# Two-layer trunk: retention and convolution mixer, cross-attention, gated feed-forward network

A Trainium2 kernel in Tile, and a series of changes to it. Each change is traced through the code, then its result is given.

The kernel first lists its work as steps and then `run` traces them in order, preparing the weights of up to `UNITS` units ahead of the step that uses them. The matrix weights and the activations that they multiply are split into F32R high and low parts, and TensorE adds three products of the parts in PSUM banks of the tag `mm`; attention uses banks of the tag `att`, in retention without the split, and token sums use the tag `nrm`. RMS scales come from `tok_sum`, which puts one number per token on the partitions, and `spread`, which lays these numbers along the columns on every partition. Most activations stay in SBUF as `blk` tiles (10 slots), temporaries as `t2` tiles (8 slots), and Tile orders all engines by the reads and writes of each tile. Convolution taps and rotary tables are background items that `run` places between steps.

## The inputs

The reference program's inputs, by name, type and shape:

~~~text
x: float32 [1, 256, 1024]
mem: float32 [1, 256, 1024]
positions: int32 [1, 256]
norm_mix_g: float32 [2, 1024]
w_in: float32 [2, 1024, 10240]
b_gate: float32 [2, 2048]
ret_gn_g: float32 [2, 2048]
w_ret_out: float32 [2, 2048, 1024]
conv_dw_w: float32 [2, 31, 1024]
conv_dw_b: float32 [2, 1024]
conv_ln_g: float32 [2, 1024]
conv_ln_b: float32 [2, 1024]
w_conv_out: float32 [2, 1024, 1024]
b_conv_out: float32 [2, 1024]
w_mix_out: float32 [2, 1024, 1024]
norm_xattn_g: float32 [2, 1024]
norm_mem_g: float32 [2, 1024]
w_xq: float32 [2, 1024, 1024]
w_xkv: float32 [2, 1024, 2048]
w_xo: float32 [2, 1024, 1024]
norm_ffn_g: float32 [2, 1024]
w_up: float32 [2, 1024, 5632]
ffn_dw_w: float32 [2, 3, 2816]
ffn_dw_b: float32 [2, 2816]
w_down: float32 [2, 2816, 1024]
norm_final_g: float32 [1024]
~~~

## The kernel

This version passes the check below.

~~~python
from contextlib import ExitStack
import concourse.bass as bass
import concourse.tile as tile
from concourse import mybir
from concourse._compat import with_exitstack
F32 = mybir.dt.float32
F32R = mybir.dt.float32r
I32 = mybir.dt.int32
AF = mybir.ActivationFunctionType
ALU = mybir.AluOpType
P = 128
D = 1024
KT = 8
N = 256
DEPTH = 2
HEADS = 4
TAPS = 31
FFN = 2816
FT = 22
CHUNK = 64
RMS_EPS = 1e-6
LN_EPS = 1e-5
MAGIC = 12582912.0
COLS = {}
_at = 0
for _n, _w in (("norm_mix_g", 8), ("b_gate", 16), ("ret_gn_g", 16), ("conv_dw_w", 8 * TAPS),
               ("conv_dw_b", 8), ("conv_ln_g", 8), ("conv_ln_b", 8), ("b_conv_out", 8),
               ("norm_xattn_g", 8), ("norm_mem_g", 8), ("norm_ffn_g", 8),
               ("ffn_dw_w", FT * 3), ("ffn_dw_b", FT)):
    COLS[_n] = (_at, _w)
    _at += _w
LAYER_COLS = _at
N_COLS = DEPTH * LAYER_COLS + 8
IN_CHUNKS = 40
Q0, K0, V0, G0, C0, S0 = 0, 4, 8, 16, 24, 32
RAWS = 3
UNITS = 5
BLOCKS = 10
CONV_END = 0
ROT_BY = 20
MEM_AT = 6
TEMPS = 8
NORM_AT = 2
def by_token(x):
    return x.rearrange("p k n -> p (k n)").rearrange("p (t d) -> p t d", t=2)
def urgent(fn):
    def wrapped(self, *args, **kwargs):
        with self.tc.high_priority():
            return fn(self, *args, **kwargs)
    return wrapped
class Trunk:
    def __init__(self, ctx, tc, io):
        self.tc, self.nc, self.io = tc, tc.nc, io
        pool = lambda name, bufs, **kw: ctx.enter_context(tc.tile_pool(name=name, bufs=bufs, **kw))
        self.cp = pool("const", 1)
        self.wp = pool("weights", 3)
        self.bp = pool("blocks", 1)
        self.sp = pool("small", 2)
        self.pp = pool("psum", 1, space=bass.MemoryType.PSUM)
        self.steps = []
        self.uid = 0
        self.raws = {}
        self.streaming = False
        self.planned = 0
        self.background = []
    def nm(self, s):
        self.uid += 1
        return f"{s}_{self.uid}"
    def block(self, dt=F32, tag="blk", bufs=BLOCKS):
        return self.bp.tile([P, KT, N], dt, name=self.nm(tag), tag=tag, bufs=bufs)
    def small(self, shape, tag, dt=F32, bufs=2):
        return self.sp.tile([P] + list(shape), dt, name=self.nm(tag), tag=tag, bufs=bufs)
    def temp(self, dt=F32):
        return self.sp.tile([P, 2, N], dt, name=self.nm("t2"), tag="t2", bufs=TEMPS)
    def bank(self, tag="mm", bufs=4):
        return self.pp.tile([P, 2, N], F32, name=self.nm(tag), tag=tag, bufs=bufs)
    def par(self, name, layer, j, w=1):
        at = COLS[name][0] + layer * LAYER_COLS + j
        return self.params[:, at:at + w]
    def step(self, fn, *units):
        self.steps.append((fn, units))
        self.planned += len(units)
    def pair(self, name, layer, c):
        src = self.io[name][layer, c]
        return (src, 0, KT, P), (src, 1024, KT, P)
    def token_pair(self, name, layer, c):
        src = self.io[name][layer, c]
        return (src, 0, 4, 256), (src, 1024, 4, 256)
    def fetch(self, src, parts=1):
        key = (src.tensor.name, src.offset)
        if key not in self.raws:
            raw = self.wp.tile([P, 2048], F32, name=self.nm("raw"), tag="raw", bufs=RAWS)
            n = src.shape[1] // parts
            for i in range(parts):
                self.nc.sync.dma_start(raw[:, i * n:i * n + n], src[:, i * n:i * n + n])
            self.raws[key] = raw
        return self.raws[key]
    def prepare(self, src, at, kt, cols):
        nc, n = self.nc, kt * cols
        raw = self.fetch(src)[:, at:at + n]
        hi = self.wp.tile([P, 1024], F32R, name=self.nm("whi"), tag="whi", bufs=UNITS)
        lo = self.wp.tile([P, 1024], F32R, name=self.nm("wlo"), tag="wlo", bufs=UNITS)
        nc.scalar.activation(hi[:, :n], raw, AF.Copy)
        nc.vector.tensor_tensor(lo[:, :n], raw, hi[:, :n].bitcast(F32), op=ALU.subtract)
        v = lambda t: t[:, :n].rearrange("p (k c) -> p k c", k=kt)
        return v(hi), v(lo)
    def run(self):
        units = [(i, u) for i, s in enumerate(self.steps) for u in s[1]]
        ready, nxt, done = {}, 0, 0
        for i, (fn, mine) in enumerate(self.steps):
            while self.streaming and nxt < len(units) and nxt < done + UNITS:
                c, u = units[nxt]
                ready.setdefault(c, []).append(self.prepare(*u))
                nxt += 1
            fn(*ready.pop(i, []))
            done += len(mine)
            for work in self.background if mine else ():
                items = work["items"]
                left = max(work["by"] - done, 0) // len(mine) + 1
                work["due"] = work["due"] + len(items) / left if items else 0.0
                while items and (work["due"] >= 1.0 or left == 1):
                    items.pop(0)()
                    work["due"] -= 1.0
    def spread_out(self, by):
        work = {"items": [], "by": by, "due": 0.0}
        self.background.append(work)
        return work
    def split(self, src, hi, lo):
        self.nc.scalar.activation(hi, src, AF.Copy)
        self.nc.vector.tensor_tensor(lo, src, hi.bitcast(F32), op=ALU.subtract)
    def feat(self, out, w, u, k0=0, first=True, last=True):
        (wh, wl), (uh, ul) = w, u
        kt = wh.shape[1]
        for k in range(kt):
            a, b = first and k == 0, last and k == kt - 1
            self.nc.tensor.matmul(out, wh[:, k, :], uh[:, k0 + k, :], start=a, stop=False)
            self.nc.tensor.matmul(out, wh[:, k, :], ul[:, k0 + k, :], start=False, stop=False)
            self.nc.tensor.matmul(out, wl[:, k, :], uh[:, k0 + k, :], start=False, stop=b)
    def tok(self, out, ws, t, u):
        uh, ul = u
        ts = slice(t * P, t * P + P)
        for k in range(KT):
            wh, wl = (x[:, k % 4, :] for x in ws[k // 4])
            self.nc.tensor.matmul(out, uh[:, k, ts], wh, start=k == 0, stop=False)
            self.nc.tensor.matmul(out, uh[:, k, ts], wl, start=False, stop=False)
            self.nc.tensor.matmul(out, ul[:, k, ts], wh, start=False, stop=k == KT - 1)
    def halves(self, x):
        t = self.temp()[:, 0, :]
        self.nc.vector.tensor_tensor(t, x[:, 0, :], x[:, 1, :], op=ALU.add)
        return t
    def tok_sum(self, parts):
        ps = self.bank("nrm", 1)
        for i in range(2):
            for j, t in enumerate(parts):
                self.nc.tensor.matmul(ps[:, 0, i:i + 1], t[:, i * P:i * P + P], self.ones[:, 0:1],
                                      start=j == 0, stop=j == len(parts) - 1)
        return ps
    def spread(self, pending):
        ps, col = pending
        for t in range(2):
            self.nc.tensor.matmul(ps[:, 1, t * P:t * P + P], col[:, t:t + 1].to_broadcast([P, P]), self.ident,
                                  start=True, stop=True)
        return ps[:, 1, :]
    def rsqrt(self, ps, eps):
        m, r = self.small([2], "rs_m"), self.small([2], "rs_r")
        self.nc.vector.tensor_scalar(m, ps[:, 0, 0:2], 1.0 / D, eps, op0=ALU.mult, op1=ALU.add)
        self.nc.gpsimd.tensor_tensor(r, m, self.mhalf, op=ALU.pow)
        return ps, r
    def ssq_add(self, k, n, h):
        nc, q = self.nc, self.temp()
        nc.scalar.activation(q[:, :n, :], h, AF.Square)
        last = self.gain == "final"
        if last and k >= 6:
            self.ssq += [q[:, i, :] for i in range(n)]
            return
        if k and n == 2:
            a = self.temp()
            nc.vector.tensor_tensor(a, self.ssq, q, op=ALU.add)
            q = a
        elif k:
            nc.vector.tensor_tensor(self.ssq[:, k % 2, :], self.ssq[:, k % 2, :], q[:, 0, :], op=ALU.add)
            q = self.ssq
        self.ssq = [self.halves(q)] if k + n == (6 if last else KT) else q
    def rms_scale(self):
        return self.rsqrt(self.tok_sum(self.ssq), RMS_EPS)
    def begin(self, gain=None):
        def fn():
            self.ssq, self.gain = None, gain
            if gain == "final":
                self.out = self.block()
            elif gain:
                self.early = self.block(F32R), self.block(F32R)
        self.step(fn)
    def gained(self, k, n):
        nc = self.nc
        if self.gain == "final":
            for i in range(k, k + n):
                at = DEPTH * LAYER_COLS + i
                nc.scalar.activation(self.out[:, i, :], self.h[:, i, :], AF.Copy, scale=self.params[:, at:at + 1])
        elif self.gain:
            t, pr = self.temp(), slice(k, k + n)
            for i in range(n):
                nc.vector.tensor_scalar(t[:, i, :], self.h[:, k + i, :], self.par(*self.gain, k + i), None,
                                        op0=ALU.mult)
            self.split(t[:, :n, :], self.early[0][:, pr, :], self.early[1][:, pr, :])
    def both(self, ps, w, u, midway=None):
        uh, ul = u
        for k in range(KT):
            if midway and k == KT // 2:
                midway()
            for f in range(2):
                (wh, wl), out = w[f], ps[:, f, :]
                a, b = k == 0 and f == 0, k == KT - 1
                mm = lambda x, y, a, b: self.nc.tensor.matmul(out, x[:, k, :], y[:, k, :], start=a, stop=b,
                                                              skip_group_check=True)
                mm(wh, uh, a, False)
                mm(wh, ul, False, False)
                mm(wl, uh, False, b)
    def each(self, ps, w, u, midway=None):
        for f in range(2):
            self.feat(ps[:, f, :], w[f], u)
            if midway and f == 0:
                midway()
    @urgent
    def scaled(self, ps):
        t = self.temp()
        self.nc.vector.tensor_tensor(t, ps, self.rstd.unsqueeze(1).to_broadcast([P, 2, N]), op=ALU.mult)
        return t
    def ahead(self, chunks, normalise):
        held = []
        def fn(*w, i, evac):
            ps = self.bank()
            held.append((ps, evac))
            midway = {1: self.scale_of_h, NORM_AT: normalise}.get(i)
            (self.each if i else self.both)(ps, w, self.early, midway)
            if i >= NORM_AT:
                for ps, evac in held:
                    evac(self.scaled(ps))
                held.clear()
        for i, (units, evac) in enumerate(chunks):
            self.step(lambda *w, i=i, evac=evac: fn(*w, i=i, evac=evac), *units)
    @urgent
    def scale_of_h(self):
        self.pending = self.rms_scale()
    @urgent
    def normalise(self, gname, layer, keep=False):
        r = self.spread(self.pending)
        if keep:
            self.rstd = self.small([N], "rstd", bufs=1)
            self.nc.scalar.activation(self.rstd, r, AF.Copy)
        return self.normed(self.h, r, gname, layer)
    def normed(self, h, rstd, gname, layer):
        nc = self.nc
        uh, ul = self.block(F32R), self.block(F32R)
        for j in range(KT // 2):
            u = self.temp()
            for i in range(2):
                k = 2 * j + i
                nc.vector.scalar_tensor_tensor(u[:, i, :], h[:, k, :], self.par(gname, layer, k),
                                               rstd, op0=ALU.mult, op1=ALU.mult)
            self.split(u, uh[:, 2 * j:2 * j + 2, :], ul[:, 2 * j:2 * j + 2, :])
        return uh, ul
    @urgent
    def residual(self, ps, k, n=2):
        h = self.h[:, k:k + n, :]
        self.nc.vector.tensor_tensor(h, ps, h, op=ALU.add)
        self.ssq_add(k, n, h)
        self.gained(k, n)
    def setup(self):
        nc, io = self.nc, self.io
        const = lambda shape, name, dt=F32: self.cp.tile([P] + shape, dt, name=name)
        self.ones = const([P], "ones")
        nc.vector.memset(self.ones, 1.0)
        self.mhalf = const([2], "mhalf")
        nc.vector.memset(self.mhalf, -0.5)
        warm = self.small([1], "warm", bufs=1)
        nc.scalar.activation(warm, self.ones[:, 0:1], AF.Square)
        self.params = const([N_COLS], "params")
        self.h = const([KT, N], "h")
        self.ident = const([P], "ident")
        self.decay = const([HEADS, 384], "decay")
        self.freq, self.pos = const([1], "freq"), const([N], "pos", I32)
        self.cos, self.sin = const([N], "cos"), const([N], "sin")
        first, second, third = (self.pair("w_in", 0, c)[0][0] for c in (C0 + 4, C0, C0 + 5))
        def x(j):
            nc.sync.dma_start(self.h[:, 2 * j:2 * j + 2, :], io["x"][:, 2 * j * N:(2 * j + 2) * N])
        nc.sync.dma_start(self.params[:, :KT], io["params"][:, :KT])
        x(0)
        self.fetch(first, 2)
        x(1)
        x(2)
        x(3)
        self.fetch(second)
        nc.sync.dma_start(self.ident, io["ident"])
        self.fetch(third)
        nc.sync.dma_start(self.params[:, KT:], io["params"][:, KT:])
        nc.sync.dma_start(self.freq, io["freq"])
        nc.sync.dma_start(self.pos, io["pos"].partition_broadcast(P))
        nc.sync.dma_start(self.decay, io["decay"])
        self.begin(("norm_mix_g", 0))
        def split_first():
            for k in range(0, KT, 2):
                self.gained(k, 2)
            self.streaming = True
        def squares():
            for k in range(0, KT, 2):
                self.ssq_add(k, 2, self.h[:, k:k + 2, :])
        self.step(split_first)
        self.step(squares)
    def rotary_tables(self):
        nc, V = self.nc, self.nc.vector
        room = self.block()
        ang, lo, acc, r, f, g, r2, f2 = (room[:, i, :] for i in range(8))
        hi_r = self.small([N], "ang_h", F32R, bufs=1)
        hi = hi_r.bitcast(F32)
        def first():
            V.tensor_copy(f, self.pos)
            V.tensor_scalar(ang, f, self.freq, None, op0=ALU.mult)
            V.tensor_copy(hi_r, ang)
            V.tensor_tensor(lo, ang, hi, op=ALU.subtract)
            V.memset(acc, 0.0)
        def frac(f, r):
            V.tensor_scalar(r, f, MAGIC, MAGIC, op0=ALU.add, op1=ALU.subtract)
            V.tensor_tensor(f, f, r, op=ALU.subtract)
        def product(part, c, most, f, r):
            if most * c < 0.25:
                V.scalar_tensor_tensor(acc, part, c, acc, op0=ALU.mult, op1=ALU.add)
                return
            V.tensor_scalar(r, part, c, MAGIC, op0=ALU.mult, op1=ALU.add)
            V.tensor_scalar(r, r, MAGIC, None, op0=ALU.subtract)
            V.scalar_tensor_tensor(f, part, c, r, op0=ALU.mult, op1=ALU.subtract)
            if most * c >= 2.0 ** 22:
                frac(f, r)
            V.tensor_tensor(acc, acc, f, op=ALU.add)
        def waves():
            V.tensor_scalar(g, acc, 0.25, None, op0=ALU.add)
            frac(acc, r)
            frac(g, r2)
        def tables():
            nc.scalar.activation(self.sin, acc, AF.Sin, scale=TWO_PI)
            nc.scalar.activation(self.cos, g, AF.Sin, scale=TWO_PI)
        pieces = [first]
        for c in TURNS:
            pieces.append(lambda c=c: product(hi, c, 2.0 ** 31, f, r))
            pieces.append(lambda c=c: product(lo, c, 2.0 ** 19, f2, r2))
        return pieces + [waves, tables]
    def memory(self, layer):
        nc = self.nc
        m = self.block()
        nc.sync.dma_start(m, self.io["mem"])
        mine, self.gain = self.ssq, None
        for k in range(0, KT, 2):
            self.ssq_add(k, 2, m[:, k:k + 2, :])
        r = self.spread(self.rms_scale())
        self.ssq = mine
        self.mem = self.normed(m, r, "norm_mem_g", layer)
        self.xk = self.block(F32R), self.block(F32R)
        self.xv = self.block(F32R), self.block(F32R)
    def mem_k(self, layer, c, midway=None):
        def fn(*w):
            ps, pr = self.bank(), slice(2 * c, 2 * c + 2)
            self.each(ps, w, self.mem, midway)
            self.split(ps, self.xk[0][:, pr, :], self.xk[1][:, pr, :])
        self.step(fn, *self.pair("w_xkv", layer, c))
    def mem_v(self, layer, c):
        def fn(*w):
            ps = self.bank()
            for t in range(2):
                self.tok(ps[:, t, :], w, t, self.mem)
            at = slice(c * 256, c * 256 + 256)
            self.split(ps, *(by_token(x)[:, :, at] for x in self.xv))
        self.step(fn, *self.token_pair("w_xkv", layer, 4 + c))
    def mixer(self, layer):
        nc, io, L = self.nc, self.io, layer
        X = {}
        X["taps"] = self.spread_out(0)
        def alloc_conv():
            X["c"], X["cc"] = self.block(), self.block()
        def start():
            X["u"] = self.normalise("norm_mix_g", L, keep=True)
        def in_step(c, evac):
            def fn(*w):
                ps = self.bank()
                for f in range(2):
                    self.feat(ps[:, f, :], w[f], X["u"])
                evac(ps)
            self.step(fn, *self.pair("w_in", L, c))
        def tap0(k):
            nc.scalar.activation(X["cc"][:, k, :], X["c"][:, k, :], AF.Identity,
                                 scale=self.par("conv_dw_w", L, k * TAPS + TAPS - 1),
                                 bias=self.par("conv_dw_b", L, k))
        def tap(k0, s):
            m = N - s
            t = self.small([4, N], "prod", bufs=2)
            for i in range(4):
                k = k0 + i
                nc.scalar.activation(t[:, i, :m], X["c"][:, k, :m], AF.Copy,
                                     scale=self.par("conv_dw_w", L, k * TAPS + TAPS - 1 - s))
            cc = X["cc"][:, k0:k0 + 4, s:]
            nc.vector.tensor_tensor(cc, cc, t[:, :, :m], op=ALU.add)
        def ev_b(ps):
            X["sb"] = self.temp()
            nc.scalar.activation(X["sb"], ps, AF.Sigmoid)
        def ev_a(ps, j):
            nc.vector.tensor_tensor(X["c"][:, 2 * j:2 * j + 2, :], ps, X["sb"], op=ALU.mult)
            tap0(2 * j)
            tap0(2 * j + 1)
            if j % 2:
                for s in range(1, TAPS):
                    X["taps"]["items"].append(lambda s=s: tap(2 * j - 2, s))
        self.step(alloc_conv)
        if L == 0:
            by = self.planned + ROT_BY
            self.step(lambda: self.spread_out(by)["items"].extend(self.rotary_tables()))
        in_b = lambda j: in_step(C0 + 4 + j, ev_b)
        in_a = lambda j: in_step(C0 + j, lambda ps: ev_a(ps, j))
        ahead = [(self.pair("w_in", L, C0 + 4 * (i % 2 == 0) + i // 2),
                  ev_b if i % 2 == 0 else lambda ps, j=i // 2: ev_a(ps, j)) for i in range(4)]
        self.ahead(ahead, start)
        for j in range(2, 4):
            in_b(j)
            in_a(j)
        def rot(ps, out):
            a, b = self.temp(), self.temp()
            bc = lambda t: t.unsqueeze(1).to_broadcast([P, 2, N])
            nc.vector.tensor_tensor(a, ps, bc(self.cos), op=ALU.mult)
            nc.vector.tensor_tensor(b, ps, bc(self.sin), op=ALU.mult)
            nc.vector.tensor_tensor(out[:, 0, :], a[:, 0, :], b[:, 1, :], op=ALU.subtract)
            nc.vector.tensor_tensor(out[:, 1, :], a[:, 1, :], b[:, 0, :], op=ALU.add)
        def scores(h):
            ps = self.bank("att", 3).rearrange("p t n -> p (t n)")
            q, k = X["q", h], X["k", h]
            for t in range(2):
                nc.tensor.matmul(ps[:, 0:256], k[:, t, 0:128], q[:, t, :], start=t == 0, stop=t == 1)
            for t in range(2):
                nc.tensor.matmul(ps[:, 256:384], k[:, t, 128:256], q[:, t, 128:256],
                                 start=t == 0, stop=t == 1)
            X["s", h] = self.small([384], "sm")
            nc.vector.tensor_tensor(X["s", h], ps[:, 0:384], self.decay[:, h, :], op=ALU.mult)
        def attend(h):
            s, v = X["s", h], X["v", h]
            for n in range(2):
                ps = self.bank("att", 3).rearrange("p t n -> p (t n)")
                nc.tensor.matmul(ps, s[:, n * P:n * P + P], v[:, 0, :], start=True, stop=n == 0)
                if n == 1:
                    nc.tensor.matmul(ps, s[:, 256:384], v[:, 1, :], start=False, stop=True)
                bs = self.small([6], "bs")
                nc.vector.bn_stats(bs, ps)
                mv = self.small([2], "mv")
                nc.vector.bn_aggr(mv, bs)
                ve = self.small([1], "ve")
                nc.vector.tensor_scalar(ve, mv[:, 1:2], LN_EPS, None, op0=ALU.add)
                rs = self.small([1], "rs")
                nc.gpsimd.tensor_tensor(rs, ve, self.mhalf[:, 0:1], op=ALU.pow)
                nm = self.small([1], "nmr")
                nc.vector.tensor_scalar(nm, mv[:, 0:1], rs, -1.0, op0=ALU.mult, op1=ALU.mult)
                o = self.temp().rearrange("p t n -> p (t n)")
                nc.scalar.activation(o, ps, AF.Identity, scale=rs, bias=nm)
                X["o", h, n] = o
        def gate(h):
            pt = [self.bank("att", 3) for _ in range(2)]
            for n in range(2):
                for f in range(4):
                    nc.tensor.transpose(pt[f // 2][:, f % 2, n * P:n * P + P],
                                        X["o", h, n][:, f * P:f * P + P], self.ident)
            hi, lo = X["y"]
            b, r = h // 2, (h % 2) * 4
            for j in range(2):
                y = self.temp()
                for i in range(2):
                    f = 2 * j + i
                    nc.vector.scalar_tensor_tensor(y[:, i, :], pt[j][:, i, :],
                                                   self.par("ret_gn_g", L, 4 * h + f),
                                                   X["g", h][:, f, :], op0=ALU.mult, op1=ALU.mult)
                self.split(y, hi[b][:, r + 2 * j:r + 2 * j + 2, :], lo[b][:, r + 2 * j:r + 2 * j + 2, :])
        def v_step(h, j):
            def fn(*w):
                ps = self.bank()
                for t in range(2):
                    self.tok(ps[:, t, :], w, t, X["u"])
                if j == 0:
                    X["v", h] = self.small([2, 512], "v", bufs=1)
                nc.scalar.activation(X["v", h][:, :, j * 256:(j + 1) * 256], ps, AF.Copy)
            self.step(fn, *self.token_pair("w_in", L, V0 + 2 * h + j))
        def ev_g(h, j):
            def fn(ps):
                if j == 0:
                    X["g", h] = self.small([4, N], "g", bufs=1)
                nc.scalar.activation(X["g", h][:, 2 * j:2 * j + 2, :], ps, AF.Silu)
            return fn
        def ev_qk(nm, h):
            def fn(ps):
                X[nm, h] = self.small([2, N], nm, bufs=1)
                rot(ps, X[nm, h])
            return fn
        def alloc_y():
            X["y"] = ([self.block(F32R), self.block(F32R)], [self.block(F32R), self.block(F32R)])
        self.step(alloc_y)
        q = lambda h: in_step(Q0 + h, ev_qk("q", h))
        k = lambda h: in_step(K0 + h, ev_qk("k", h))
        g = lambda h: [in_step(G0 + 2 * h + j, ev_g(h, j)) for j in range(2)]
        do = lambda f, h: self.step(lambda: f(h))
        v_step(0, 0)
        v_step(0, 1)
        q(0)
        k(0)
        g(0)
        do(scores, 0)
        for h in range(1, HEADS):
            q(h)
            do(attend, 0) if h == 1 else None
            k(h)
            v_step(h, 0)
            do(gate, h - 1) if h > 1 else None
            v_step(h, 1)
            do(gate, 0) if h == 1 else None
            do(scores, h)
            g(h)
            do(attend, h)
        def alloc_gates():
            X["gt"] = (self.block(), self.block())
        self.step(alloc_gates)
        for j in range(8):
            def ev(ps, j=j):
                for i in range(2):
                    k = 2 * j + i
                    nc.scalar.activation(X["gt"][k // 8][:, k % 8, :], ps[:, i, :], AF.Sigmoid,
                                         bias=self.par("b_gate", L, k))
            in_step(S0 + j, ev)
            if j == 1:
                do(gate, 3)
        def conv_end():
            X["taps"]["by"] = self.planned - 1
            self.step(lambda: conv_norm())
        def alloc_m():
            X["m"] = self.block()
        self.step(alloc_m)
        for f in range(KT):
            def fn(*w, f=f):
                if f % 2 == 0:
                    X["ps"] = self.bank()
                hi, lo = X["y"]
                out = X["ps"][:, f % 2, :]
                for b in range(2):
                    self.feat(out, w[b], (hi[b], lo[b]), first=b == 0, last=b == 1)
                if f % 2:
                    pr = slice(f - 1, f + 1)
                    nc.vector.tensor_tensor(X["m"][:, pr, :], X["ps"], X["gt"][0][:, pr, :], op=ALU.mult)
            self.step(fn, *self.pair("w_ret_out", L, f))
            if f == MEM_AT:
                self.step(lambda: self.memory(L))
            if f == CONV_END:
                conv_end()
        def pair_sum(b):
            x, y = (self.small([4, N], "prod", bufs=2) for _ in range(2))
            nc.vector.tensor_tensor(x, b[:, 0:4, :], b[:, 4:8, :], op=ALU.add)
            nc.vector.tensor_tensor(y[:, 0:2, :], x[:, 0:2, :], x[:, 2:4, :], op=ALU.add)
            return self.tok_sum([self.halves(y)])
        def conv_norm():
            cc, sq = X["cc"], X["c"]
            ps = pair_sum(cc)
            mu = self.small([2], "mu")
            nc.scalar.activation(mu, ps[:, 0, 0:2], AF.Copy, scale=1.0 / D)
            bc = lambda t: t.unsqueeze(1).to_broadcast([P, KT, N])
            nc.vector.tensor_tensor(cc, cc, bc(self.spread((ps, mu))), op=ALU.subtract)
            nc.scalar.activation(sq, cc, AF.Square)
            r = self.spread(self.rsqrt(pair_sum(sq), LN_EPS))
            nc.vector.tensor_tensor(cc, cc, bc(r), op=ALU.mult)
            for k in range(KT):
                nc.scalar.activation(cc[:, k, :], cc[:, k, :], AF.Silu,
                                     scale=self.par("conv_ln_g", L, k),
                                     bias=self.par("conv_ln_b", L, k))
            X["z"] = self.block(F32R), self.block(F32R)
            self.split(cc, *X["z"])
        def alloc_mm():
            X["mm"] = self.block(F32R), self.block(F32R)
        self.step(alloc_mm)
        for j in range(4):
            def fn(*w, j=j):
                ps = self.bank()
                for f in range(2):
                    self.feat(ps[:, f, :], w[f], X["z"])
                t = self.temp()
                for f in range(2):
                    k = 2 * j + f
                    nc.vector.scalar_tensor_tensor(t[:, f, :], ps[:, f, :], self.par("b_conv_out", L, k),
                                                   X["gt"][1][:, k, :], op0=ALU.add, op1=ALU.mult)
                pr = slice(2 * j, 2 * j + 2)
                m = X["m"][:, pr, :]
                nc.vector.tensor_tensor(m, m, t, op=ALU.add)
                self.split(m, X["mm"][0][:, pr, :], X["mm"][1][:, pr, :])
            self.step(fn, *self.pair("w_conv_out", L, j))
        self.mem_k(L, 0)
        self.begin()
        for j in range(4):
            def fn(*w, j=j):
                ps = self.bank()
                self.each(ps, w, X["mm"])
                self.residual(ps, 2 * j)
            self.step(fn, *self.pair("w_mix_out", L, j))
    def cross(self, layer):
        nc, io, L = self.nc, self.io, layer
        X = {}
        def start():
            X["u"] = self.normalise("norm_xattn_g", L)
            X["o"] = self.block(F32R), self.block(F32R)
        self.mem_k(L, 1, self.scale_of_h)
        self.mem_k(L, 2, start)
        self.mem_k(L, 3)
        def q_step(h):
            def fn(*w):
                ps = self.bank()
                for f in range(2):
                    self.feat(ps[:, f, :], w[f], X["u"])
                X["q", h] = self.temp(F32R), self.temp(F32R)
                self.split(ps, *X["q", h])
            self.step(fn, *self.pair("w_xq", L, h))
        def three(out, a, b, first, last):
            self.nc.tensor.matmul(out, a[0], b[0], start=first, stop=False)
            self.nc.tensor.matmul(out, a[0], b[1], start=False, stop=False)
            self.nc.tensor.matmul(out, a[1], b[0], start=False, stop=last)
        def scores(h):
            ps = self.bank("att", 3)
            for t in range(2):
                for k in range(2):
                    three(ps[:, t, :], [x[:, k, t * P:t * P + P] for x in X["q", h]],
                          [x[:, 2 * h + k, :] for x in self.xk], k == 0, k == 1)
            mx = self.small([2], "mx")
            nc.vector.tensor_reduce(mx, ps, op=ALU.max, axis=mybir.AxisListType.X)
            nb = self.small([2], "nb")
            nc.vector.tensor_scalar(nb, mx, -0.0625, None, op0=ALU.mult)
            p = self.temp()
            sm = self.small([2], "smx")
            for t in range(2):
                nc.scalar.activation(p[:, t, :], ps[:, t, :], AF.Exp, scale=0.0625,
                                     bias=nb[:, t:t + 1], accum_out=sm[:, t:t + 1])
            rc = self.small([2], "rc")
            nc.vector.reciprocal(rc, sm)
            for t in range(2):
                nc.vector.tensor_scalar(p[:, t, :], p[:, t, :], rc[:, t:t + 1], None, op0=ALU.mult)
            X["p", h] = p
        def turn(h):
            pt = self.bank("att", 3)
            for t in range(2):
                for m in range(2):
                    nc.tensor.transpose(pt[:, m, t * P:t * P + P], X["p", h][:, t, m * P:m * P + P], self.ident)
            X["p", h] = self.temp(F32R), self.temp(F32R)
            self.split(pt, *X["p", h])
        def attend(h):
            s = X["p", h]
            ps = self.bank("att", 3)
            for f in range(2):
                at = slice(h * 256 + f * P, h * 256 + f * P + P)
                for m in range(2):
                    three(ps[:, f, :], [by_token(x)[:, m, at] for x in self.xv], [x[:, m, :] for x in s],
                          m == 0, m == 1)
            self.split(ps, X["o"][0][:, 2 * h:2 * h + 2, :], X["o"][1][:, 2 * h:2 * h + 2, :])
        do = lambda f, h: self.step(lambda: f(h))
        q_step(0)
        q_step(1)
        do(scores, 0)
        q_step(2)
        do(scores, 1)
        q_step(3)
        do(scores, 2)
        self.mem_v(L, 0)
        do(turn, 0)
        do(scores, 3)
        self.mem_v(L, 1)
        do(attend, 0)
        do(turn, 1)
        self.mem_v(L, 2)
        do(attend, 1)
        do(turn, 2)
        self.mem_v(L, 3)
        do(turn, 3)
        do(attend, 2)
        do(attend, 3)
        self.begin(("norm_ffn_g", L))
        for j in range(4):
            def fn(*w, j=j):
                ps = self.bank()
                (self.each if j else self.both)(ps, w, X["o"])
                self.residual(ps, 2 * j)
            self.step(fn, *self.pair("w_xo", L, j))
    def ffn(self, layer):
        nc, io, L = self.nc, self.io, layer
        X = {}
        def start():
            X["u"] = self.normalise("norm_ffn_g", L, keep=True)
            X["a"] = [(self.block(F32R), self.block(F32R)) for _ in range(3)]
        ahead = []
        for j in range(FT // 2):
            def up(w):
                ps = self.bank()
                for f in range(2):
                    self.feat(ps[:, f, :], w[f], X["u"])
                return ps
            def gate(ps, j):
                if j < 2:
                    x = ps
                else:
                    x = self.temp()
                    nc.scalar.activation(x, ps, AF.Copy)
                g = self.temp()
                wt = lambda k, i: self.par("ffn_dw_w", L, 3 * k + i)
                for f in range(2):
                    k = 2 * j + f
                    nc.scalar.activation(g[:, f, :], x[:, f, :], AF.Identity, scale=wt(k, 2),
                                         bias=self.par("ffn_dw_b", L, k))
                for s in (1, 2):
                    for f in range(2):
                        k = 2 * j + f
                        nc.vector.scalar_tensor_tensor(g[:, f, s:], x[:, f, :N - s], wt(k, 2 - s), g[:, f, s:],
                                                       op0=ALU.mult, op1=ALU.add)
                nc.scalar.activation(g, g, AF.Silu)
                X["g"] = g
            def val(ps, j):
                a = self.temp()
                nc.vector.tensor_tensor(a, ps, X["g"], op=ALU.mult)
                hi, lo = X["a"][j // 4]
                pr = slice(2 * (j % 4), 2 * (j % 4) + 2)
                self.split(a, hi[:, pr, :], lo[:, pr, :])
            chunks = [(self.pair("w_up", L, 11 + j), lambda ps, j=j: gate(ps, j)),
                      (self.pair("w_up", L, j), lambda ps, j=j: val(ps, j))]
            if j < 2:
                ahead += chunks
            if j == 1:
                self.ahead(ahead, start)
            if j >= 2:
                for units, evac in chunks:
                    self.step(lambda *w, evac=evac: evac(up(w)), *units)
        self.begin(("norm_mix_g", L + 1) if L + 1 < DEPTH else "final")
        for f in range(KT):
            def fn(*w, f=f):
                if f % 2 == 0 or f == KT - 1:
                    X["ps"] = self.bank()
                at = f % 2 if f < KT - 2 else 0
                for b in range(3):
                    self.feat(X["ps"][:, at, :], w[b], X["a"][b], first=b == 0, last=b == 2)
                if f >= KT - 2:
                    self.residual(X["ps"][:, 0:1, :], f, 1)
                elif f % 2:
                    self.residual(X["ps"], f - 1)
            most, rest = io["w_down"][L, f], io["w_down_rest"][L, f // 2]
            self.step(fn, (most, 0, KT, P), (most, 1024, KT, P), (rest, f % 2 * 768, 6, P))
    def final(self):
        def fn():
            nc = self.nc
            r = self.spread(self.rms_scale())
            y = self.block()
            for j in range(4):
                pr = slice(2 * j, 2 * j + 2)
                nc.vector.tensor_tensor(y[:, pr, :], self.out[:, pr, :], r.unsqueeze(1).to_broadcast([P, 2, N]),
                                        op=ALU.mult)
                queue = nc.scalar if j % 2 else nc.sync
                queue.dma_start(self.io["y"][:, 2 * j * N:(2 * j + 2) * N], y[:, pr, :])
        self.step(fn)
def _turns():
    from fractions import Fraction
    import math
    pi = Fraction(314159265358979323846264338327950288419716939937510, 10 ** 50)
    rest, out = 1 / (2 * pi), []
    for _ in range(5):
        e = math.floor(math.log2(float(rest)))
        q = Fraction(2) ** (e - 11)
        c = (rest // q) * q
        out.append(float(c))
        rest -= c
    return out
TURNS = _turns()
TWO_PI = 6.283185307179586
@with_exitstack
def trunk(ctx: ExitStack, tc, io):
    t = Trunk(ctx, tc, io)
    t.setup()
    for layer in range(DEPTH):
        t.mixer(layer)
        t.cross(layer)
        t.ffn(layer)
    t.final()
    t.run()
def kernel(x, mem, positions, norm_mix_g, w_in, b_gate, ret_gn_g, w_ret_out, conv_dw_w, conv_dw_b,
           conv_ln_g, conv_ln_b, w_conv_out, b_conv_out, w_mix_out, norm_xattn_g, norm_mem_g, w_xq,
           w_xkv, w_xo, norm_ffn_g, w_up, ffn_dw_w, ffn_dw_b, w_down, norm_final_g):
    import numpy as np
    import concourse.bacc as bacc
    from concourse.bass_utils import run_bass_kernel_spmd
    def cols_on_partitions(a):
        a = np.asarray(a)
        return a.reshape(N, KT, P).transpose(2, 1, 0).reshape(P, KT * N)
    def chunks(w, ks, cols, split=None):
        w = np.asarray(w)
        ll, kk, ff = w.shape
        w = w.reshape(ll, ks, P, ff // cols, cols // P, P)
        w = w.transpose(0, 3, 2, 4, 1, 5) if split is None else w.transpose(0, 3, 2, 1, 4, 5)
        return np.ascontiguousarray(w).reshape(ll, ff // cols, P, ks * cols)
    def mixed(w, a, b):
        w = np.asarray(w)
        parts = [chunks(w[:, :, :a], 8, 256), chunks(w[:, :, a:b], 8, 256, "k")]
        if b < w.shape[2]:
            parts.append(chunks(w[:, :, b:], 8, 256))
        return np.concatenate(parts, axis=1)
    per_layer = dict(norm_mix_g=norm_mix_g, b_gate=b_gate, ret_gn_g=ret_gn_g, conv_dw_w=conv_dw_w,
                     conv_dw_b=conv_dw_b, conv_ln_g=conv_ln_g, conv_ln_b=conv_ln_b, b_conv_out=b_conv_out,
                     norm_xattn_g=norm_xattn_g, norm_mem_g=norm_mem_g, norm_ffn_g=norm_ffn_g,
                     ffn_dw_w=ffn_dw_w, ffn_dw_b=ffn_dw_b)
    blocks = []
    for layer in range(DEPTH):
        for name in COLS:
            a = np.asarray(per_layer[name])[layer]
            if a.ndim == 1:
                a = a.reshape(-1, P).T
            else:
                taps = a.shape[0]
                a = a.reshape(taps, -1, P).transpose(2, 1, 0).reshape(P, -1)
            blocks.append(a)
    blocks.append(np.asarray(norm_final_g).reshape(-1, P).T)
    params = np.ascontiguousarray(np.concatenate(blocks, axis=1))
    n = np.arange(N)
    visible = (n[None, :] // CHUNK) >= (n[:, None] // CHUNK)
    decay = np.zeros((P, HEADS, 384), np.float32)
    for h in range(HEADS):
        g = 1.0 - 2.0 ** (-5.0 - h)
        full = np.where(visible, g ** np.abs(n[None, :] - n[:, None]), 0.0) / 16.0
        decay[:, h, :256] = full[:128]
        decay[:, h, 256:] = full[128:, 128:]
    freq = (1.0 / (10000.0 ** (np.arange(0, 256, 2) / 256.0))).astype(np.float32).reshape(P, 1)
    arrays = {
        "x": cols_on_partitions(x), "mem": cols_on_partitions(mem),
        "pos": np.asarray(positions).reshape(-1), "params": params,
        "decay": decay, "ident": np.eye(P, dtype=np.float32), "freq": freq,
        "w_in": mixed(w_in, 2048, 4096), "w_ret_out": chunks(w_ret_out, 16, 128, "k"),
        "w_conv_out": chunks(w_conv_out, 8, 256), "w_mix_out": chunks(w_mix_out, 8, 256),
        "w_xq": chunks(w_xq, 8, 256), "w_xkv": mixed(w_xkv, 1024, 2048), "w_xo": chunks(w_xo, 8, 256),
        "w_up": chunks(w_up, 8, 256), "w_down": chunks(np.asarray(w_down)[:, :2048], 16, 128, "k"),
        "w_down_rest": chunks(np.asarray(w_down)[:, 2048:], 6, 256),
    }
    nc = bacc.Bacc("TRN2", target_bir_lowering=False, num_devices=1)
    io, feeds = {}, {}
    for name, a in arrays.items():
        a = np.ascontiguousarray(a)
        feeds[f"in_{name}_dram"] = a
        io[name] = nc.dram_tensor(f"in_{name}_dram", a.shape, mybir.dt.from_np(a.dtype), kind="ExternalInput").ap()
    io["y"] = nc.dram_tensor("out_0_dram", (P, KT * N), F32, kind="ExternalOutput").ap()
    with tile.TileContext(nc, schedule_with_timeline_sim=True) as tc:
        trunk(tc, io)
    r = run_bass_kernel_spmd(nc, [feeds], core_ids=[0])
    y = r.results[0]["out_0_dram"].reshape(P, KT, N).transpose(2, 1, 0)
    return np.ascontiguousarray(y).reshape(1, N, D)
~~~

## The check

Each version is built for the chip and then run in the instruction-level simulator with its race detector on. The run must end, and the outputs must be finite and agree with the reference within bounds. A version can fail by a data race (a PSUM bank conflict among them), a semaphore race, a deadlock, NaN or inf, wrong values, a read of memory that it has not written, or a refusal by the build. The simulator fills memory that was never written with NaN and refuses most reads of bytes that still belong to an earlier tile. Tile gives a tile its slot at its first write; tiles of one tag take their slots in the order in which the code first writes them, while other ready work may be reordered; a deadlock over slots is found when the kernel is built.

## Change 1, to the kernel above

~~~diff
--- before.py
+++ after.py
@@ -37,8 +37,10 @@
 UNITS = 5
 BLOCKS = 10
 CONV_END = 0
+STT = 0
 ROT_BY = 20
 MEM_AT = 6
+PRE = 1
 TEMPS = 8
 NORM_AT = 2
 def by_token(x):
@@ -155,11 +157,14 @@
                 self.nc.tensor.matmul(ps[:, 0, i:i + 1], t[:, i * P:i * P + P], self.ones[:, 0:1],
                                       start=j == 0, stop=j == len(parts) - 1)
         return ps
+    def diagonal(self, ps, col):
+        d = self.temp()[:, 0, :]
+        for t in range(2):
+            self.nc.vector.tensor_scalar(d[:, t * P:t * P + P], self.ident, col[:, t:t + 1], None, op0=ALU.mult)
+        return ps, d
     def spread(self, pending):
-        ps, col = pending
-        for t in range(2):
-            self.nc.tensor.matmul(ps[:, 1, t * P:t * P + P], col[:, t:t + 1].to_broadcast([P, P]), self.ident,
-                                  start=True, stop=True)
+        ps, d = pending
+        self.nc.tensor.matmul(ps[:, 1, :], self.ones, d, start=True, stop=True)
         return ps[:, 1, :]
     def rsqrt(self, ps, eps):
         m, r = self.small([2], "rs_m"), self.small([2], "rs_r")
@@ -231,7 +236,7 @@
         def fn(*w, i, evac):
             ps = self.bank()
             held.append((ps, evac))
-            midway = {1: self.scale_of_h, NORM_AT: normalise}.get(i)
+            midway = (None, self.scale_of_h, None, None)[i] if i != NORM_AT else normalise
             (self.each if i else self.both)(ps, w, self.early, midway)
             if i >= NORM_AT:
                 for ps, evac in held:
@@ -391,6 +396,12 @@
                                  bias=self.par("conv_dw_b", L, k))
         def tap(k0, s):
             m = N - s
+            if s % 8 < STT:
+                for k in range(k0, k0 + 4):
+                    cc = X["cc"][:, k, s:]
+                    nc.vector.scalar_tensor_tensor(cc, X["c"][:, k, :m], self.par("conv_dw_w", L, k * TAPS + TAPS - 1 - s),
+                                                   cc, op0=ALU.mult, op1=ALU.add)
+                return
             t = self.small([4, N], "prod", bufs=2)
             for i in range(4):
                 k = k0 + i
@@ -590,7 +601,10 @@
                 nc.vector.tensor_tensor(m, m, t, op=ALU.add)
                 self.split(m, X["mm"][0][:, pr, :], X["mm"][1][:, pr, :])
             self.step(fn, *self.pair("w_conv_out", L, j))
-        self.mem_k(L, 0)
+            if j == MEM_AT - KT:
+                self.step(lambda: self.memory(L))
+        if PRE:
+            self.mem_k(L, 0)
         self.begin()
         for j in range(4):
             def fn(*w, j=j):
@@ -604,9 +618,9 @@
         def start():
             X["u"] = self.normalise("norm_xattn_g", L)
             X["o"] = self.block(F32R), self.block(F32R)
-        self.mem_k(L, 1, self.scale_of_h)
-        self.mem_k(L, 2, start)
-        self.mem_k(L, 3)
+        self.mem_k(L, PRE, self.scale_of_h)
+        self.mem_k(L, 1 + PRE, start)
+        self.mem_k(L, 2 + PRE)
         def q_step(h):
             def fn(*w):
                 ps = self.bank()
@@ -657,6 +671,8 @@
             self.split(ps, X["o"][0][:, 2 * h:2 * h + 2, :], X["o"][1][:, 2 * h:2 * h + 2, :])
         do = lambda f, h: self.step(lambda: f(h))
         q_step(0)
+        if not PRE:
+            self.mem_k(L, 3)
         q_step(1)
         do(scores, 0)
         q_step(2)
~~~

This change makes `spread` one matmul of `self.ones` with the pair's second member, adds `diagonal`, and puts the `midway` choice and the `mem_k` chunk numbers behind constants. Two things are to be checked: whether the second member reaching `spread` from `rsqrt` and `conv_norm` has the N columns of `ps[:, 1, :]`, and whether `PRE` makes `mem_k` write each chunk of `self.xk` exactly once before `scores`.

`scale_of_h` stores `self.rms_scale()` in `self.pending`, which is what `rsqrt` returns. `rsqrt` still ends in `return ps, r`, where `r` is `self.small([2], "rs_r")`: 128 partitions by 2 columns. The new `spread` binds it to `d` and issues `self.nc.tensor.matmul(ps[:, 1, :], self.ones, d, start=True, stop=True)`. The bank is `[P, 2, N]`, so the output has 256 columns. The Trainium skill's TensorE page defines a matmul as lhsT.T @ rhs, so 128 by 128 ones times 128 by 2 gives 2 columns, not 256.

`conv_norm` passes `(ps, mu)` with `mu` also two columns wide, the same fault. Its step follows `w_ret_out` f = 0, while layer 0's `ahead` calls `normalise` at i = 2, so `normalise` meets it first.

`PRE` is 1: `mixer` runs chunk 0, `cross` runs 1, 2 and 3, and chunk c writes rows 2c and 2c + 1 of eight. That place holds. The build stops at the `spread` inside layer 0's first `normalise`.

Verdict: the build refuses it.

Result: the version was refused by the build.

~~~text
AssertionError: matmul output free dimension mismatch: expected 2 (rhs free dimension), but got 256
  line 385, in start: X["u"] = self.normalise("norm_mix_g", L, keep=True)
  line 51, in wrapped: return fn(self, *args, **kwargs)
  line 252, in normalise: r = self.spread(self.pending)
  line 167, in spread: self.nc.tensor.matmul(ps[:, 1, :], self.ones, d, start=True, stop=True)
~~~

## Change 2, to the kernel above

~~~diff
--- before.py
+++ after.py
@@ -155,17 +155,20 @@
                 self.nc.tensor.matmul(ps[:, 0, i:i + 1], t[:, i * P:i * P + P], self.ones[:, 0:1],
                                       start=j == 0, stop=j == len(parts) - 1)
         return ps
+    def diagonal(self, ps, col):
+        d = self.temp()[:, 0, :]
+        for t in range(2):
+            self.nc.vector.tensor_scalar(d[:, t * P:t * P + P], self.ident, col[:, t:t + 1], None, op0=ALU.mult)
+        return ps, d
     def spread(self, pending):
-        ps, col = pending
-        for t in range(2):
-            self.nc.tensor.matmul(ps[:, 1, t * P:t * P + P], col[:, t:t + 1].to_broadcast([P, P]), self.ident,
-                                  start=True, stop=True)
+        ps, d = pending
+        self.nc.tensor.matmul(ps[:, 1, :], self.ones, d, start=True, stop=True)
         return ps[:, 1, :]
     def rsqrt(self, ps, eps):
         m, r = self.small([2], "rs_m"), self.small([2], "rs_r")
         self.nc.vector.tensor_scalar(m, ps[:, 0, 0:2], 1.0 / D, eps, op0=ALU.mult, op1=ALU.add)
         self.nc.gpsimd.tensor_tensor(r, m, self.mhalf, op=ALU.pow)
-        return ps, r
+        return self.diagonal(ps, r)
     def ssq_add(self, k, n, h):
         nc, q = self.nc, self.temp()
         nc.scalar.activation(q[:, :n, :], h, AF.Square)
@@ -562,7 +565,7 @@
             mu = self.small([2], "mu")
             nc.scalar.activation(mu, ps[:, 0, 0:2], AF.Copy, scale=1.0 / D)
             bc = lambda t: t.unsqueeze(1).to_broadcast([P, KT, N])
-            nc.vector.tensor_tensor(cc, cc, bc(self.spread((ps, mu))), op=ALU.subtract)
+            nc.vector.tensor_tensor(cc, cc, bc(self.spread(self.diagonal(ps, mu))), op=ALU.subtract)
             nc.scalar.activation(sq, cc, AF.Square)
             r = self.spread(self.rsqrt(pair_sum(sq), LN_EPS))
             nc.vector.tensor_tensor(cc, cc, bc(r), op=ALU.mult)
~~~

This change has `diagonal` scale `self.ident` by each token column into a temporary, which `spread` multiplies by `self.ones` in one matmul. Two things are to be checked: whether summing `d` over partitions puts each token's value in its own column of `ps[:, 1, :]` on every partition, and whether `d` can hold a `t2` slot from `scale_of_h` to `normalise` without blocking the temporaries written between.

`tok_sum` puts token 128i + m on partition m, column i, and `r` and `mu` keep that layout. `diagonal` writes `self.ident` times `col[:, t:t + 1]` into columns 128t to 128t + 127, so column 128t + m holds col[m, t] on partition m and zero on the other 127. With lhsT.T @ rhs and a 128 by 128 `self.ones`, each output partition receives the sum of that column, a single nonzero term. `d` has 256 columns, as has `ps[:, 1, :]`, so every partition gets each token's value in its own column.

`d` takes one of eight `t2` slots. In `ahead`, `scale_of_h` is the midway of i = 1, which evacuates nothing, and `normalise` is the midway of i = 2, before its evacuations. In `cross` they are midways of `mem_k` chunks 1 and 2, whose `split` fills `self.xk`. Background items use `prod` tiles, an `ang_h` tile and a block. `memory`, `conv_norm` and `final` spread at once. Hence `spread` reads `d` before the next `t2` tile is first written, and the slot comes free.

Verdict: it passes the check.

Result: the version passed the check.

## Change 3, on top of change 2

~~~diff
--- before.py
+++ after.py
@@ -565,7 +565,7 @@
             mu = self.small([2], "mu")
             nc.scalar.activation(mu, ps[:, 0, 0:2], AF.Copy, scale=1.0 / D)
             bc = lambda t: t.unsqueeze(1).to_broadcast([P, KT, N])
-            nc.vector.tensor_tensor(cc, cc, bc(self.spread(self.diagonal(ps, mu))), op=ALU.subtract)
+            nc.vector.tensor_tensor(cc, cc, bc(self.spread((ps, mu))), op=ALU.subtract)
             nc.scalar.activation(sq, cc, AF.Square)
             r = self.spread(self.rsqrt(pair_sum(sq), LN_EPS))
             nc.vector.tensor_tensor(cc, cc, bc(r), op=ALU.mult)
~~~

This change hands `mu` itself to `spread` in `conv_norm`, without the call to `diagonal`. Two things are to be checked: whether the pair's second member in that call has the shape and contents that the matmul into `ps[:, 1, :]` needs, and whether the later `spread(self.rsqrt(pair_sum(sq), LN_EPS))` still receives a diagonal built from the scale of each token.

In `conv_norm`, `mu` is `self.small([2], "mu")`, filled from `ps[:, 0, 0:2]`: 128 partitions by 2 columns, the mean of token 128t + m on partition m, column t. `spread` unpacks the pair as `ps, d` and issues one matmul with `self.ones` stationary and `d` moving into `ps[:, 1, :]`, which is N = 256 columns wide. A moving operand of 2 columns gives 2 output columns, so output and operand disagree. The contents are wrong as well: ones times `mu` would add 128 tokens' means together. The widths are met first, since they are fixed when the instruction is made.

`rsqrt` ends in `return self.diagonal(ps, r)`, whose `d` is `self.temp()[:, 0, :]`, 256 columns with each token's scale on the diagonal. The later `spread(self.rsqrt(pair_sum(sq), LN_EPS))` is therefore sound, and so is layer 0's `normalise`, which is traced earlier.

The step after `w_ret_out` f = 0 runs `conv_norm`, and the build refuses its first `spread`, the one for the mean.

Verdict: the build refuses it.

Result: the version was refused by the build.

~~~text
AssertionError: matmul output free dimension mismatch: expected 2 (rhs free dimension), but got 256
  line 115, in run: fn(*ready.pop(i, []))
  line 537, in <lambda>: self.step(lambda: conv_norm())
  line 568, in conv_norm: nc.vector.tensor_tensor(cc, cc, bc(self.spread((ps, mu))), op=ALU.subtract)
  line 165, in spread: self.nc.tensor.matmul(ps[:, 1, :], self.ones, d, start=True, stop=True)
~~~

## Change 4, on top of change 2

~~~diff
--- before.py
+++ after.py
@@ -37,8 +37,10 @@
 UNITS = 5
 BLOCKS = 10
 CONV_END = 0
+STT = 0
 ROT_BY = 20
 MEM_AT = 6
+PRE = 1
 TEMPS = 8
 NORM_AT = 2
 def by_token(x):
@@ -224,7 +226,6 @@
             self.feat(ps[:, f, :], w[f], u)
             if midway and f == 0:
                 midway()
-    @urgent
     def scaled(self, ps):
         t = self.temp()
         self.nc.vector.tensor_tensor(t, ps, self.rstd.unsqueeze(1).to_broadcast([P, 2, N]), op=ALU.mult)
@@ -234,7 +235,7 @@
         def fn(*w, i, evac):
             ps = self.bank()
             held.append((ps, evac))
-            midway = {1: self.scale_of_h, NORM_AT: normalise}.get(i)
+            midway = (None, self.scale_of_h, None, None)[i] if i != NORM_AT else normalise
             (self.each if i else self.both)(ps, w, self.early, midway)
             if i >= NORM_AT:
                 for ps, evac in held:
@@ -394,6 +395,12 @@
                                  bias=self.par("conv_dw_b", L, k))
         def tap(k0, s):
             m = N - s
+            if s % 8 < STT:
+                for k in range(k0, k0 + 4):
+                    cc = X["cc"][:, k, s:]
+                    nc.vector.scalar_tensor_tensor(cc, X["c"][:, k, :m], self.par("conv_dw_w", L, k * TAPS + TAPS - 1 - s),
+                                                   cc, op0=ALU.mult, op1=ALU.add)
+                return
             t = self.small([4, N], "prod", bufs=2)
             for i in range(4):
                 k = k0 + i
@@ -593,12 +600,15 @@
                 nc.vector.tensor_tensor(m, m, t, op=ALU.add)
                 self.split(m, X["mm"][0][:, pr, :], X["mm"][1][:, pr, :])
             self.step(fn, *self.pair("w_conv_out", L, j))
-        self.mem_k(L, 0)
+            if j == MEM_AT - KT:
+                self.step(lambda: self.memory(L))
+        if PRE:
+            self.mem_k(L, 0)
         self.begin()
         for j in range(4):
             def fn(*w, j=j):
                 ps = self.bank()
-                self.each(ps, w, X["mm"])
+                (self.each if j or PRE else self.both)(ps, w, X["mm"])
                 self.residual(ps, 2 * j)
             self.step(fn, *self.pair("w_mix_out", L, j))
     def cross(self, layer):
@@ -607,9 +617,9 @@
         def start():
             X["u"] = self.normalise("norm_xattn_g", L)
             X["o"] = self.block(F32R), self.block(F32R)
-        self.mem_k(L, 1, self.scale_of_h)
-        self.mem_k(L, 2, start)
-        self.mem_k(L, 3)
+        self.mem_k(L, PRE, self.scale_of_h)
+        self.mem_k(L, 1 + PRE, start)
+        self.mem_k(L, 2 + PRE)
         def q_step(h):
             def fn(*w):
                 ps = self.bank()
@@ -660,6 +670,8 @@
             self.split(ps, X["o"][0][:, 2 * h:2 * h + 2, :], X["o"][1][:, 2 * h:2 * h + 2, :])
         do = lambda f, h: self.step(lambda: f(h))
         q_step(0)
+        if not PRE:
+            self.mem_k(L, 3)
         q_step(1)
         do(scores, 0)
         q_step(2)
~~~

This change takes `@urgent` off `scaled`, selects `midway` from a tuple, and adds the constants `STT` and `PRE` with branches that depend on them. Two things are to be checked: whether `scaled` at ordinary priority still lets the held `mm` banks and `t2` slots be released in a workable order, and whether `memory` and all four `mem_k` chunks run once per layer, in order, under the printed constants.

`ahead` takes one of four `mm` banks at each of i = 0, 1 and 2; at i = 2 the loop over `held` reads all three through `scaled`. `self.rstd` is written by `normalise` in that step's midway, earlier in the code. The `t2` tiles follow in code order: `d`, last read by `spread`; four `u` in `normed`, each last read by its `split`; then each `scaled` tile, read by its `evac`. In the mixer it lives beside one `X["sb"]`, in the FFN beside `X["g"]` and `a`, so at most three of eight slots. Each last read precedes, in the code, the first write that could need the slot. Priority changes neither that order nor the tracked dependences, so no circle forms.

`MEM_AT` is 6, so `memory` runs after `w_ret_out` f = 6; `j == MEM_AT - KT` asks for j = -2 and never holds, nor does `s % 8 < STT` with `STT` = 0. With `PRE` = 1, `mixer` issues chunk 0 and `cross` chunks 1, 2, 3; `if not PRE` is skipped. Rows 0 to 7 of `self.xk` are each written once before `scores`.

Verdict: it passes the check.

Result: the version passed the check.

## Change 5, to the kernel above

~~~diff
--- before.py
+++ after.py
@@ -34,10 +34,11 @@
 IN_CHUNKS = 40
 Q0, K0, V0, G0, C0, S0 = 0, 4, 8, 16, 24, 32
 RAWS = 3
-UNITS = 5
+UNITS = 4
 BLOCKS = 10
-CONV_END = 0
+CONV_END = 1
 ROT_BY = 20
+SB = 1
 MEM_AT = 6
 TEMPS = 8
 NORM_AT = 2
@@ -144,6 +145,10 @@
             self.nc.tensor.matmul(out, uh[:, k, ts], wh, start=k == 0, stop=False)
             self.nc.tensor.matmul(out, uh[:, k, ts], wl, start=False, stop=False)
             self.nc.tensor.matmul(out, ul[:, k, ts], wh, start=False, stop=k == KT - 1)
+    def three(self, out, a, b, first, last):
+        self.nc.tensor.matmul(out, a[0], b[0], start=first, stop=False)
+        self.nc.tensor.matmul(out, a[0], b[1], start=False, stop=False)
+        self.nc.tensor.matmul(out, a[1], b[0], start=False, stop=last)
     def halves(self, x):
         t = self.temp()[:, 0, :]
         self.nc.vector.tensor_tensor(t, x[:, 0, :], x[:, 1, :], op=ALU.add)
@@ -425,25 +430,30 @@
             bc = lambda t: t.unsqueeze(1).to_broadcast([P, 2, N])
             nc.vector.tensor_tensor(a, ps, bc(self.cos), op=ALU.mult)
             nc.vector.tensor_tensor(b, ps, bc(self.sin), op=ALU.mult)
-            nc.vector.tensor_tensor(out[:, 0, :], a[:, 0, :], b[:, 1, :], op=ALU.subtract)
-            nc.vector.tensor_tensor(out[:, 1, :], a[:, 1, :], b[:, 0, :], op=ALU.add)
+            r = self.temp()
+            nc.vector.tensor_tensor(r[:, 0, :], a[:, 0, :], b[:, 1, :], op=ALU.subtract)
+            nc.vector.tensor_tensor(r[:, 1, :], a[:, 1, :], b[:, 0, :], op=ALU.add)
+            self.split(r, *out)
         def scores(h):
             ps = self.bank("att", 3).rearrange("p t n -> p (t n)")
             q, k = X["q", h], X["k", h]
+            at = lambda x, t, n: [y[:, t, n] for y in x]
             for t in range(2):
-                nc.tensor.matmul(ps[:, 0:256], k[:, t, 0:128], q[:, t, :], start=t == 0, stop=t == 1)
+                self.three(ps[:, 0:256], at(k, t, slice(0, P)), at(q, t, slice(0, N)), t == 0, t == 1)
             for t in range(2):
-                nc.tensor.matmul(ps[:, 256:384], k[:, t, 128:256], q[:, t, 128:256],
-                                 start=t == 0, stop=t == 1)
-            X["s", h] = self.small([384], "sm")
-            nc.vector.tensor_tensor(X["s", h], ps[:, 0:384], self.decay[:, h, :], op=ALU.mult)
+                self.three(ps[:, 256:384], at(k, t, slice(P, N)), at(q, t, slice(P, N)), t == 0, t == 1)
+            s = self.temp().rearrange("p t n -> p (t n)")[:, :384]
+            nc.vector.tensor_tensor(s, ps[:, 0:384], self.decay[:, h, :], op=ALU.mult)
+            X["s", h] = [self.small([384], "s" + x, F32R, SB) for x in ("h", "l")]
+            self.split(s, *X["s", h])
         def attend(h):
             s, v = X["s", h], X["v", h]
             for n in range(2):
                 ps = self.bank("att", 3).rearrange("p t n -> p (t n)")
-                nc.tensor.matmul(ps, s[:, n * P:n * P + P], v[:, 0, :], start=True, stop=n == 0)
+                at = lambda x: [y[:, x * P:x * P + P] for y in s]
+                self.three(ps, at(n), [x[:, 0, :] for x in v], True, n == 0)
                 if n == 1:
-                    nc.tensor.matmul(ps, s[:, 256:384], v[:, 1, :], start=False, stop=True)
+                    self.three(ps, at(2), [x[:, 1, :] for x in v], False, True)
                 bs = self.small([6], "bs")
                 nc.vector.bn_stats(bs, ps)
                 mv = self.small([2], "mv")
@@ -479,8 +489,8 @@
                 for t in range(2):
                     self.tok(ps[:, t, :], w, t, X["u"])
                 if j == 0:
-                    X["v", h] = self.small([2, 512], "v", bufs=1)
-                nc.scalar.activation(X["v", h][:, :, j * 256:(j + 1) * 256], ps, AF.Copy)
+                    X["v", h] = [self.small([2, 512], "v" + x, F32R, 1) for x in ("h", "l")]
+                self.split(ps, *(x[:, :, j * 256:(j + 1) * 256] for x in X["v", h]))
             self.step(fn, *self.token_pair("w_in", L, V0 + 2 * h + j))
         def ev_g(h, j):
             def fn(ps):
@@ -490,7 +500,7 @@
             return fn
         def ev_qk(nm, h):
             def fn(ps):
-                X[nm, h] = self.small([2, N], nm, bufs=1)
+                X[nm, h] = [self.small([2, N], nm + x, F32R, 1) for x in ("h", "l")]
                 rot(ps, X[nm, h])
             return fn
         def alloc_y():
@@ -531,7 +541,7 @@
                 do(gate, 3)
         def conv_end():
             X["taps"]["by"] = self.planned - 1
-            self.step(lambda: conv_norm())
+            self.step(lambda: urgent(conv_norm)(self))
         def alloc_m():
             X["m"] = self.block()
         self.step(alloc_m)
@@ -556,7 +566,7 @@
             nc.vector.tensor_tensor(x, b[:, 0:4, :], b[:, 4:8, :], op=ALU.add)
             nc.vector.tensor_tensor(y[:, 0:2, :], x[:, 0:2, :], x[:, 2:4, :], op=ALU.add)
             return self.tok_sum([self.halves(y)])
-        def conv_norm():
+        def conv_norm(_):
             cc, sq = X["cc"], X["c"]
             ps = pair_sum(cc)
             mu = self.small([2], "mu")
@@ -615,15 +625,11 @@
                 X["q", h] = self.temp(F32R), self.temp(F32R)
                 self.split(ps, *X["q", h])
             self.step(fn, *self.pair("w_xq", L, h))
-        def three(out, a, b, first, last):
-            self.nc.tensor.matmul(out, a[0], b[0], start=first, stop=False)
-            self.nc.tensor.matmul(out, a[0], b[1], start=False, stop=False)
-            self.nc.tensor.matmul(out, a[1], b[0], start=False, stop=last)
         def scores(h):
             ps = self.bank("att", 3)
             for t in range(2):
                 for k in range(2):
-                    three(ps[:, t, :], [x[:, k, t * P:t * P + P] for x in X["q", h]],
+                    self.three(ps[:, t, :], [x[:, k, t * P:t * P + P] for x in X["q", h]],
                           [x[:, 2 * h + k, :] for x in self.xk], k == 0, k == 1)
             mx = self.small([2], "mx")
             nc.vector.tensor_reduce(mx, ps, op=ALU.max, axis=mybir.AxisListType.X)
@@ -652,7 +658,7 @@
             for f in range(2):
                 at = slice(h * 256 + f * P, h * 256 + f * P + P)
                 for m in range(2):
-                    three(ps[:, f, :], [by_token(x)[:, m, at] for x in self.xv], [x[:, m, :] for x in s],
+                    self.three(ps[:, f, :], [by_token(x)[:, m, at] for x in self.xv], [x[:, m, :] for x in s],
                           m == 0, m == 1)
             self.split(ps, X["o"][0][:, 2 * h:2 * h + 2, :], X["o"][1][:, 2 * h:2 * h + 2, :])
         do = lambda f, h: self.step(lambda: f(h))
~~~

This change splits retention's q, k, v and scores into F32R high and low parts, lowers `UNITS`, and runs `conv_norm` urgently one `w_ret_out` step later. Two things are to be checked: whether each head's last reads of its one-slot tiles, such as `sh` and `vh`, precede the next head's first writes, and whether `conv_norm` follows every tap on `X["cc"]` and finds `blk` slots for `X["z"]`.

For h = 1 the steps include, in this order, `q(1)`, `attend` 0, `k(1)`, `v_step(1, 0)`, `scores` 1, `attend` 1; later heads finish `attend` h - 1 before `q(h)`. `qh`, `ql`, `kh`, `kl` are last read by `scores` h - 1, before `q(h)`. `vh`, `vl`, `sh`, `sl` are last read by `attend` h - 1, before `v_step(h, 0)` and `scores` h. One slot each suffices. In `t2`, two `o` tiles wait for `gate` while `rot` holds `a`, `b` and `r`: five of eight slots. These tags take 19 KiB per partition where 11 stood, and one fewer `whi` and `wlo` returns 8. `nxt < done + UNITS` reuses a weight slot only after its step.

`conv_end` sets `by` to `planned - 1` after f = 1. After step f = 0, `by - done` is 1, so `left` is 1 // 2 + 1 = 1 and every tap is issued; `conv_norm` follows f = 1. Urgency leaves the dependences on `X["cc"]` in force. When `X["z"]` is first written, `X["c"]` has had its last read in `pair_sum(sq)`. Live blocks are four of `X["y"]`, two of `X["gt"]`, `X["m"]` and `X["cc"]`: eight, and two more make `BLOCKS` = 10.

Verdict: it passes the check.

Result: the version passed the check.
